# A change to a kernel

A Trainium2 kernel in Tile. Each change is traced through the code before it is run; then its result is given, and at the end why.

## The inputs

From the reference program:

~~~python
D_MODEL = 2048
BATCH = 1
SEQ = 256
DEPTH = 2
N_EVEN = (DEPTH + 1) // 2
N_ODD = DEPTH // 2
SSD_WIDTH = D_MODEL
SSD_HEAD_DIM = 64
SSD_HEADS = SSD_WIDTH // SSD_HEAD_DIM
SSD_GROUPS = 4
SSD_STATE = 128
SSD_CONV = 4
SSD_CHUNK = 256
SSD_CONV_DIM = SSD_WIDTH + 2 * SSD_GROUPS * SSD_STATE
ATT_HEADS = 16
ATT_HEAD_DIM = 128
ATT_WIDTH = ATT_HEADS * ATT_HEAD_DIM
MOBA_BLOCK = 256
MOBA_TOPK = 3
MOBA_Q_CHUNK = 64
ROPE_THETA = 500000.0
ROPE_DIM = ATT_HEAD_DIM // 4
_Z_END = SSD_WIDTH
_XBC_END = _Z_END + SSD_CONV_DIM
_DT_END = _XBC_END + SSD_HEADS
_Q_END = _DT_END + ATT_WIDTH
_K_END = _Q_END + ATT_WIDTH
_V_END = _K_END + ATT_WIDTH
IN0_WIDTH = _V_END + ATT_WIDTH
SPLITS0 = (_Z_END, _XBC_END, _DT_END, _Q_END, _K_END, _V_END)
MIX0_WIDTH = SSD_WIDTH + ATT_WIDTH
S5_WIDTH = D_MODEL
S5_GROUP = 16
S5_GROUPS = S5_WIDTH // S5_GROUP
S5_STATE = 64
S5_SCAN_CHUNK = 128
S5_C_STD = 0.5
DEEPNORM_ALPHA = (2 * DEPTH) ** 0.25
DEEPNORM_BETA = (8 * DEPTH) ** -0.25
~~~

The reference program's inputs, by name, type and shape:

~~~text
x: float32 [1, 256, 2048]
in0_w: float32 [1, 2048, 13344]
conv_w: float32 [1, 4, 3072]
conv_b: float32 [1, 3072]
dt_bias: float32 [1, 32]
a_log: float32 [1, 32]
ssd_d: float32 [1, 32]
ssd_norm_g: float32 [1, 2048]
out0_w: float32 [1, 4096, 2048]
in1_w: float32 [1, 2048, 4096]
s5_lam_re: float32 [1, 128, 64]
s5_lam_im: float32 [1, 128, 64]
s5_log_dt: float32 [1, 128]
s5_b_re: float32 [1, 128, 64, 16]
s5_b_im: float32 [1, 128, 64, 16]
s5_c_re: float32 [1, 128, 16, 64]
s5_c_im: float32 [1, 128, 16, 64]
s5_d: float32 [1, 2048]
glu_w: float32 [1, 2048, 4096]
out1_w: float32 [1, 2048, 2048]
ln_g: float32 [2, 2048]
ln_b: float32 [2, 2048]
~~~

## The kernel

This version passes the check below. Parts that the changes do not touch are left out, as marked.

~~~python
import math
from collections import deque
from contextlib import ExitStack
import numpy as np
import concourse.bass as bass
from concourse import mybir
F32 = mybir.dt.float32
F32R = mybir.dt.float32r
AF = mybir.ActivationFunctionType
OP = mybir.AluOpType
PSUM = bass.MemoryType.PSUM
DRAM = bass.MemoryType.DRAM
P = 128
S = 256
D = 2048
KT = D // P
UK = 2
CU = KT // UK
# ... lines 19 to 25 stand in the diff
NEG = -1e30
SCALE = 128.0 ** -0.5
MAGIC = 12582912.0
PI_C1 = 6.28125
PI_C2 = float(np.float16(2 * math.pi - PI_C1))
PI_C3 = 2 * math.pi - PI_C1 - PI_C2
PI_LIM = 3.1415925
SLOT = np.array([[8 * (q // 4) + 4 * (q % 2) + 2 * ((q // 2 % 2) ^ h) + q // 2 % 2 for q in range(64)] for h in range(2)])
DUP = np.concatenate([SLOT[:, 4 * b : 4 * b + 4].reshape(-1) for b in range(16)])
GORDER = [16 * h + p + 8 * i for h in range(8) for p in range(8) for i in range(2)]
CONST = {}
PARAM = {}
def _fields(table, spec):
    at = 0
    for name, n in spec:
        table[name] = (at, at + n)
        at += n
    return at
NCONST = _fields(CONST, [("ident", 128), ("causal", 256), ("tril", 128), ("smask", 4),
                         ("kmask", 16), ("sgn", 2), ("rope", 256)])
NPARAM = _fields(PARAM, [("convw", 96), ("convb", 24), ("normg", 16), ("ln0g", 16), ("ln0b", 16),
                         ("ssdd", 32), ("dtb", 1), ("alog", 1), ("s5d", 64)])
def _constants():
    c = np.zeros((P, NCONST), np.float32)
    def put(name, a):
        lo, hi = CONST[name]
        c[: a.shape[0], lo:hi] = a.reshape(a.shape[0], -1)
    i = np.arange(P)
    put("ident", np.eye(P, dtype=np.float32))
    causal = np.zeros((P, 256), np.float32)
    causal[:, 128:] = np.where(i[None, :] <= i[:, None], 0.0, NEG)
    put("causal", causal)
    put("tril", (i[None, :] >= i[:, None]).astype(np.float32))
    put("smask", (i[:, None] % 4 == np.arange(4)[None, :]).astype(np.float32))
    put("kmask", ((i[:, None] // 4) % 16 == np.arange(16)[None, :]).astype(np.float32))
    sg = np.where(i < 64, -1.0, 1.0).astype(np.float32)
    put("sgn", np.stack([sg, -sg], 1))
    inv = np.float32(500000.0) ** (-(np.arange(16, dtype=np.float32) * np.float32(2.0) / np.float32(32)))
    ang = np.arange(S, dtype=np.float32)[:, None] * inv[None, :].astype(np.float32)
    cos, sin = np.cos(ang).astype(np.float32).T, np.sin(ang).astype(np.float32).T
    one, zero = np.ones_like(cos), np.zeros_like(cos)
    put("rope", np.concatenate([cos, one, cos, one, sin, zero, -sin, zero], 0))
    return c
def _chunk(w):
    k, n = w.shape
    return w.reshape(k // (UK * P), UK, P, n // 512, 512).transpose(3, 0, 2, 1, 4).reshape(-1, P, UK * 512)
def _chunk4(w):
    k, n = w.shape
    return w.reshape(k // (4 * P), 4, P, n // 256, 256).transpose(3, 0, 2, 1, 4).reshape(-1, P, UK * 512)
def _blocks(w0, w1, order):
    w0, w1 = (w.reshape(KT // 2, 2, P, 512)[order] for w in (w0, w1))
    pairs = [[w0[:, 0], w1[:, 1]], [w0[:, 1], w1[:, 0]]]
    return np.stack([np.concatenate(p, 2) for p in pairs], 1).reshape(-1, P, UK * 512)
def _layout(inp):
    f = {k: np.asarray(v) for k, v in inp.items()}
    x = f["x"][0]
    a = {}
    a["consts"] = _constants()
    a["xt"] = np.ascontiguousarray(x.T.reshape(KT, P, S).transpose(1, 0, 2))
    a["xn"] = np.ascontiguousarray(x.reshape(2, P, 4, 512).transpose(2, 1, 0, 3))
    w = f["in0_w"][0]
    z, xs, b, c, dt = w[:, :2048], w[:, 2048:4096], w[:, 4096:4608], w[:, 4608:5120], w[:, 5120:5152]
    q, k, v, g = (w[:, 5152 + 2048 * i : 7200 + 2048 * i] for i in range(4))
    perm = np.concatenate([np.r_[0:16, 32:48, 16:32, 48:128] + 128 * h for h in range(16)])
    q, k = q[:, perm], k[:, perm]
    a["wdt"] = np.ascontiguousarray(dt.reshape(KT, P, 32).transpose(1, 0, 2))
    cols = [_chunk(b)] + [_chunk4(m) for m in (c, xs, z)]
    for h in range(4):
        cols += [(_chunk if i == 2 else _chunk4)(m[:, 512 * h : 512 * h + 512]) for i, m in enumerate((q, k, v, g))]
    a["wi0"] = np.concatenate(cols, 0)
    w = f["out0_w"][0].reshape(32, P, D)
    order = list(range(16, 28)) + list(range(16)) + list(range(28, 32))
    tail = list(range(16, 32)) + list(range(16))
    a["wo0"] = np.concatenate([_chunk(w[tail if c == 3 else order, :, 512 * c : 512 * c + 512].reshape(4096, 512)) for c in range(4)], 0)
    w = f["in1_w"][0]
    a["wi1"] = np.concatenate([_chunk(w[:, :512]), _chunk4(w[:, 512:2048]), _chunk(w[:, 2048:])], 0)
    gw = f["glu_w"][0]
    w = np.stack([gw[:, :512].reshape(D, 2, 256), gw[:, 2048:2560].reshape(D, 2, 256)], 2)
    first = [0, 1, 2, 3, 4, 5, 8, 9, 10, 11, 12, 13, 6, 7, 14, 15]
    w = _chunk(w.reshape(D, 1024))
    blocks = [_blocks(gw[:, 512 * g : 512 * g + 512], gw[:, 2048 + 512 * g : 2560 + 512 * g], STEPS) for g in (1, 2, 3)]
# ... lines 107 to 141 left out
def trunk(tc, io, out):
    nc = tc.nc
    V, A, G, T = nc.vector, nc.scalar, nc.gpsimd, nc.tensor
    count = [0]
    def nm(s):
        count[0] += 1
        return f"{s}_{count[0]}"
    with ExitStack() as top:
        enter = top.enter_context
        cst = enter(tc.tile_pool(name="cst", bufs=1))
        slot = enter(tc.tile_pool(name="slot", bufs=1))
        st = enter(tc.tile_pool(name="st", bufs=4))
        main = enter(tc.tile_pool(name="main", bufs=1, space=PSUM))
        dram = enter(tc.tile_pool(name="dram", bufs=1, space=DRAM))
# ... lines 156 to 181 left out
        def inline(engine):
            pin = ExitStack()
            if engine in line:
                pin.enter_context(tc.issue_after(line[engine].ins))
# ... lines 186 to 191 left out
        def split_high(n, raw, wh):
            with inline(A):
                ins = A.activation(wh, raw, AF.Copy)
# ... lines 195 to 197 left out
        def split(n, raw, wh, wl, high=None):
# ... lines 199 to 206 left out
        def split_to(i):
            while nsplit[0] <= min(i, len(units) - 1):
                n = nsplit[0]
                if n in early:
                    early.pop(n)()
                if n in special:
                    special.pop(n)(n)
                    continue
                raw = st.tile([P, UK, 512], F32, tag="raw", name=nm("raw"))
                if n == 0:
                    wh = st.tile([P, UK, 512], F32R, tag="wh", name=nm("wh"))
# ... lines 218 to 220 left out
                    for k in range(UK):
                        xpart(k)
                        chained(A, A.activation, wh[:, k, :], raw[:, k, :], AF.Copy)
# ... lines 224 to 227 left out
                if n == FIRST + 1:
                    for e in (nc.sync, A, V):
                        line.pop(e, None)
# ... lines 231 to 234 left out
                wh = pool.tile([P, UK, 512], F32R, tag=th, name=nm("wh"))
                wl = pool.tile([P, UK, 512], F32R, tag=tl, name=nm("wl"))
                split(n, raw, wh, wl)
        jobs = deque()
# ... lines 239 to 241 left out
        turnno = [0]
        def run(job):
            with ExitStack() as pin:
                for ins in splits.get(min(unit[0] + 2, nsplit[0] - 1), ()):
                    pin.enter_context(tc.issue_after(ins.ins))
                job()
        def pump(left):
            n = -(-len(jobs) // max(left, 1))
            for _ in range(n):
                run(jobs.popleft())
# ... lines 252 to 256 left out
        def drain():
            while jobs:
                run(jobs.popleft())
# ... lines 260 to 263 left out
        def banks():
            turnno[0] += 1
            return [main.tile([P, 512], F32, tag=f"m{turnno[0] % 2}{o}", name=nm("main")) for o in range(2)]
        def xmm(ps, o, wpair, j, hk, start, stop, cs=slice(0, 2 * S), acc=None):
# ... lines 268 to 274 left out
        def pairmm(ps, wpair, j, o, hk, start, stop, terms=(0, 1)):
# ... lines 276 to 284 left out
        def product_pairs(hl, wide=None):
            ps = wide or banks()
            nu = CU if wide else CU // 2
            for u in range(nu):
                split_to(unit[0] + 3)
                wpair = ready.pop(unit[0])
# ... lines 291 to 303 left out
        def joined(dst, p):
            A.activation(dst, p[:, S : 2 * S], AF.Copy)
            V.tensor_tensor(dst, p[:, 0:S], dst, op=OP.add)
        def wmm(ps, u, nu, hl, wpair, late=None):
# ... lines 308 to 324 left out
        def product(kind, hl, nu=CU, prelude=None, late=None):
            ps = banks()
            for u in range(nu):
# ... lines 328 to 330 left out
                wpair = ready.pop(unit[0])
# ... lines 332 to 341 left out
        def product_pair(hl, between, after):
            pss = [banks(), banks()]
            for lo, hi in ((0, CU - 2), (CU - 2, CU)):
                for n, ps in enumerate(pss):
                    for u in range(lo, hi):
                        split_to(unit[0] + 3)
                        wpair = ready.pop(unit[0])
                        for j in range(UK):
                            for o in range(2):
                                xmm(ps, o, wpair, j, hl(u * UK + j), u == 0 and j == 0, u == CU - 1 and j == UK - 1)
                        unit[0] += 1
                        pump(hi - 1 - u)
                    if hi == CU:
# ... lines 355 to 357 left out
        def product_apart(hl, nu, nk, after, mid=None, spare=None):
            ps = banks()
            for u in range(nu - nk):
                split_to(min(unit[0] + 3 + u, unit[0] + nu - u + 3))
                wpair = ready.pop(unit[0])
# ... lines 363 to 369 left out
            for o in range(2):
                parted = 2 if spare and o == 1 else 0
                for i in range(nk - parted):
                    split_to(min(base + i + 3, base + nk + 3))
                    u = nu - nk + i
                    with ExitStack() as pin:
                        if mid and o == 1 and i == nk - 2:
                            pin.enter_context(tc.issue_after(mid().ins))
# ... lines 378 to 392 left out
            for i in range(nk):
                ready.pop(base + i)
# ... lines 395 to 417 left out
        auxp = ax.enter_context(tc.tile_pool(name="auxp", bufs=4, space=PSUM))
        with ExitStack() as l0:
            wk = l0.enter_context(tc.tile_pool(name="wk", bufs=1))
            pp = l0.enter_context(tc.tile_pool(name="pp", bufs=1))
            def a4(shape, dt=F32):
                return wk.tile(shape, dt, tag="a4", bufs=6, name=nm("a4"))
            def b3(shape):
                return wk.tile(shape, F32, tag="b3", bufs=4, name=nm("b3"))
            def c2(shape):
                return wk.tile(shape, F32, tag="c2", bufs=3, name=nm("c2"))
            def xpiece(i):
                def go():
# ... lines 430 to 433 left out
                    f(A, A.activation, xh[:, ks, :], xr, AF.Copy)
# ... lines 435 to 438 left out
            for i in range(1, CU):
# ... lines 440 to 443 left out
            def xpart(k):
                xr = xr0[k]
                chained(A, A.activation, xh[:, k, :], xr, AF.Copy)
# ... lines 447 to 453 left out
            def dt_mm():
                wdt = a4([P, KT, 32])
                nc.sync.dma_start(wdt, io["wdt"])
                wdp = wk.tile([P, KT, 64], F32R, tag="a4", bufs=6, name="wdp")
                A.activation(wdp[:, :, 0:32], wdt, AF.Copy)
# ... lines 459 to 467 left out
            def dt_jobs():
                h = {}
                def soft1():
                    h["d"], h["e"] = ([cf0[0:32, r, 3072 + S * i : 3072 + S * i + S] for i in range(4)] for r in range(2))
                    sx, na, e, r = h["d"]
                    A.activation(na, hdt["p"][32:64, :], AF.Copy)
# ... lines 474 to 505 left out
                def turn():
# ... lines 507 to 512 left out
                    A.activation(dts.rearrange("p t h -> p (t h)"), px[:, 0:64], AF.Copy)
                    A.activation(cums.rearrange("p t h -> p (t h)"), px[:, 64:128], AF.Copy)
                return [soft1, soft2, series(7, 3), series(3, -1), soft4, cumsum, cumstore, turn]
            cw = PR("convw").rearrange("p (f k) -> p f k", k=4)
            cb = PR("convb")
            def conv_jobs(ps, ft, f0, acc):
# ... lines 519 to 528 left out
                jobs.extend([tap(f0 + o, p) for o, p in enumerate(ps)])
            def silu_job(dst, acc):
                jobs.append(lambda: A.activation(dst, acc, AF.Silu))
# ... lines 532 to 536 left out
            jobs.append(dt_mm)
# ... lines 538 to 541 left out
            for i in range(2):
                conv_jobs(product_pairs(xpair), 4, 2 * i, acc)
                if i == 0:
                    jobs.append(dts_todo.popleft())
# ... lines 546 to 548 left out
            def cb_job(gs):
                def go():
# ... lines 551 to 554 left out
                    for px, g in zip(pxs, gs):
                        V.tensor_tensor(cbm[:, g, 0:128], px[:, 0:128], C("tril"), op=OP.mult)
                        A.activation(cbm[:, g, 128:256], px[:, 128:256], AF.Copy)
# ... lines 558 to 598 left out
            def table_jobs():
# ... lines 600 to 604 left out
                def parts():
# ... lines 606 to 651 left out
                return [parts, norms, parts2, weights, power(1, 0, 0), power(2, 1, 0), signed] + [qpower(i) for i in (3, 2, 1, 0)]
# ... lines 653 to 676 left out
            def block_jobs(b):
# ... lines 678 to 683 left out
                def loads():
                    bc = h["bc"] = pp.tile([P, 4, 8, 16], F32, tag="bc", name=nm("bc"))
                    nc.sync.dma_start(bc.rearrange("p a g m -> p (a g m)"), io["s5bc"][b].rearrange("p a g m -> p (a g m)"))
                    bt = h["bt"] = pp.tile([P, 2, 4, 64], F32, tag="bt", bufs=2, name=nm("bt"))
                    nc.sync.dma_start(bt.rearrange("p r a n -> p (r a n)"), io["s5bt"][b])
                    lt = h["lt"] = pp.tile([P, 4, 2, 64], F32, tag="lt", bufs=2, name=nm("lt"))
# ... lines 690 to 693 left out
                def wides():
                    bc = h["bc"]
                    bb = h["bb"] = pp.tile([P, 8, 16, 4], F32, tag="bb", bufs=2, name=nm("bb"))
# ... lines 697 to 702 left out
                def fcs():
                    bc = h["bc"]
                    ft = h["ft"] = pp.tile([P, 8, 16, 4], F32, tag="ft", bufs=2, name=nm("ft"))
# ... lines 706 to 725 left out
                def pes():
                    pk = hk["pk"] = aux()
                    for n, d in enumerate((pend.pop(), h)):
# ... lines 729 to 735 left out
                def mts():
# ... lines 737 to 743 left out
                    A.activation(om.rearrange("p a m t -> p (a m t)"), hk["pk"], AF.Copy, scale=sm[:, 0:1])
# ... lines 745 to 755 left out
            dt_turn = dts_todo.pop()
            back.extend(dts_todo)
            back.extend([lambda: None, dt_turn, cb_job((0, 1)), cb_job((2, 3))])
            back.extend(trig_jobs() + table_jobs())
            goal[0] = unit[0] + 4 * CU
            xs = cf0[:, 0, :].rearrange("p (t n) -> p t n", t=2)
            held = deque()
            def xs_jobs(j):
# ... lines 764 to 767 left out
                def back():
# ... lines 769 to 771 left out
                    for t in (1, 0):
                        A.activation(xs[:, t, 512 * j : 512 * j + 512], pxs[t], AF.Copy)
                while held:
                    jobs.append(held.popleft())
# ... lines 776 to 783 left out
            def head_jobs(k):
# ... lines 785 to 825 left out
                rest = lambda: None
                return [rest, rest, decay, weigh, apply, comb] if b else [load, rest, decay, weigh]
# ... lines 828 to 852 left out
            for j in range(4):
                for i in range(2):
                    ps = product_pairs(xpair)
                    jobs.append(sumsilu(ps, sz[:, 4 * j + 2 * i : 4 * j + 2 * i + 2, :]))
                if j == 0:
                    jobs.extend(held)
                    goal[0] = unit[0] + 6 * CU
                    back.extend(skewed([head_jobs(k) for k in range(16)]))
# ... lines 861 to 863 left out
            def rope_jobs(dst):
# ... lines 865 to 875 left out
                for i in range(2):
                    jobs.append(rot(i, product_pairs(xpair)))
            def attn_jobs(g, qT, kT, v, sg):
                for hp in range(2):
                    hold = {}
                    def score(i, hp=hp, hold=hold):
                        def go():
                            h = 2 * hp + i
                            if i == 0:
                                hold["sn"] = b3([P, 2, 384])
                                hold["mx"] = wk.tile([P, 4], F32, tag="mx", bufs=2, name=nm("mx"))
                                hold["sm"] = wk.tile([P, 4], F32, tag="sm", bufs=2, name=nm("sm"))
# ... lines 888 to 900 left out
                    def turn(hold=hold):
# ... lines 902 to 912 left out
                        for i in (1, 0):
                            A.activation(pT[:, i, :], pxs[i][:, 0:384], AF.Copy)
                    def pv(hp=hp, hold=hold):
# ... lines 916 to 930 left out
                        A.activation(ybh[:, f : f + 2, :], sv, AF.Copy)
                        V.tensor_tensor(ybl[:, f : f + 2, :], sv, ybh[:, f : f + 2, :].bitcast(F32), op=OP.subtract)
                    jobs.extend([score(0), score(1), turn, pv])
            for g in range(4):
# ... lines 935 to 940 left out
                jobs.extend([lambda ps=ps, v=v, t=t: A.activation(v[:, t, :], ps[t], AF.Copy) for t in range(2)])
                if g == 0:
                    finish()
                    back.append(rms_job)
                    back.extend([scale_job(2 * f) for f in range(8)])
                    for b in range(16):
                        back.extend(block_jobs(b) + [phasor_job(b)])
                    goal[0] = unit[0] + 13 * CU + 6 * CU
                sg = a4([P, 4, S])
                for i in range(2):
                    ps = product_pairs(xpair)
                    jobs.append(sumsilu(ps, sg[:, 2 * i : 2 * i + 2, :]))
# ... lines 953 to 955 left out
            def ya_job(i):
                def go():
                    fs = slice(4 * i, 4 * i + 4)
                    A.activation(yah[:, fs, :], sz[:, fs, :], AF.Copy)
                    V.tensor_tensor(yal[:, fs, :], sz[:, fs, :], yah[:, fs, :].bitcast(F32), op=OP.subtract)
                return go
            for i in range(4):
                jobs.insert(3 * i, ya_job(i))
# ... lines 964 to 979 left out
            ps = product("x", mixhl, 2 * CU, prelude=lambda u: drain() if u == 4 else None)
            x1[0] = big("D", [P, 2, D])
            jobs.append(lambda ps=ps: res0(a4([P, 2, 512]), ps, 0, (0, 1)))
            for j in range(1, 3):
                ps = product("x", mixhl, 2 * CU)
                if j < 2:
                    jobs.append(lambda ps=ps, j=j: res0(a4([P, 2, 512]), ps, j, (0, 1)))
# ... lines 987 to 995 left out
        with ExitStack() as lt:
            tp = lt.enter_context(tc.tile_pool(name="tp", bufs=1))
            keep[0], keep[1] = tp, range(unit[0] + 2 * CU - NKEEP, unit[0] + 2 * CU)
            jobs.append(lambda ps=ps: res0(tp.tile([P, 2, 512], F32, tag="xr", name="xr2"), ps, 2, (0, 1)))
# ... lines 1000 to 1005 left out
            def turn(t, f0):
# ... lines 1007 to 1009 left out
                px = tail[t, f0] = aux()
                with inline(T):
                    end = line[T] = transpose4(px, [x1n[:, t, f * P : f * P + P] for f in range(f0, f0 + 4)])
                return end
            def shifted(t, f0, engine=A):
                px = tail[t, f0]
                vt = tail[t, f0] = tp.tile([P, 4, P], F32, tag="vt", bufs=2, name=nm("vt"))
                for i in range(4):
                    f = f0 + i
# ... lines 1019 to 1023 left out
            def parted(t, f0):
                pv = tail[t, f0].rearrange("p f (c s) -> p f s c", s=4)
                hv, lv = (x1t[n][:, f0 : f0 + 4, P * t : P * t + P].rearrange("p f (s c) -> p f s c", s=4) for n in "hl")
                chained(A, A.activation, hv, pv, AF.Copy)
# ... lines 1028 to 1037 left out
            def norm(t):
                chained(V, V.reciprocal, mr0[:, t, 2:3], mr0[:, t, 2:3])
                for i in range(2):
                    xv = x1n[:, t, 1024 * i : 1024 * i + 1024]
                    chained(V, V.tensor_scalar, xv, xv, mr0[:, t, 0:1], mr0[:, t, 2:3], op0=OP.subtract, op1=OP.mult)
# ... lines 1043 to 1048 left out
            def mid():
                for f in (0, 4, 8, 12):
                    end = turn(0, f)
                return end
            product_apart(tailhl, 2 * CU, NKEEP, after0, mid)
# ... lines 1054 to 1072 left out
            def x1part(ps, t, us):
                xh, xl = x1t["h"], x1t["l"]
                sl = slice(t * P, t * P + P)
                for u in us:
# ... lines 1077 to 1083 left out
                    if t == 1:
                        ready.pop(base + u)
            first1 = banks()
            x1part(first1, 0, range(5))
            turn(1, 0)
            turn(1, 4)
            x1part(first1, 0, (5, 6))
            turn(1, 8)
            turn(1, 12)
# ... lines 1093 to 1101 left out
            for u in range(CU):
                x1part(first1, 1, (u,))
                split_to(min(base + CU + u, base + CU + 3))
            unit[0] = base + CU
            line.pop(V)
            line.pop(A)
        ax.close()
        with ExitStack() as l1:
            wk = l1.enter_context(tc.tile_pool(name="wk1", bufs=2))
            scan = l1.enter_context(ExitStack())
            scanps = l1.enter_context(ExitStack())
            ws = scan.enter_context(tc.tile_pool(name="ws", bufs=2))
            sp = scanps.enter_context(tc.tile_pool(name="sp", bufs=1, space=PSUM))
            turnps = [lambda j: sp.tile([P, 2, 512], F32, tag=("dec", "enc")[j % 2], name=nm("turn"))[:, 0, :]]
            def w1(tag, shape, bufs=2, dt=F32):
                pool = ws if tag in ("ut", "um", "wt", "rt", "ys") else wk
                return pool.tile(shape, dt, tag=tag, bufs=bufs, name=nm(tag))
# ... lines 1119 to 1123 left out
            def u_first(ps):
                def go():
                    px = sp.tile([P, 2, 512], F32, tag="enc", name=nm("turn"))
                    uts = [w1("ut", [P, 2, S]) for i in range(2)]
                    for t in range(2):
                        row = w1(("p1", "p2")[t], [P, 2, 256]).rearrange("p a n -> p (a n)")
                        A.activation(row, ps[t], AF.Copy)
                        transpose4(px[:, t, :], [row[:, f * P : f * P + P] for f in range(4)])
                        pv = px[:, t, :].rearrange("p (f s c) -> p f s c", f=4, s=4)
                        for i in range(2):
                            uv = uts[i].rearrange("p f (s t c) -> p t f s c", s=4, t=2)
                            A.activation(uv[:, t], pv[:, 2 * i : 2 * i + 2], AF.Copy)
# ... lines 1136 to 1138 left out
            def u_sum(ps, ut):
                for o in range(2):
                    dst = folded(ut[:, o, :])
                    high, low = (ps[o][:, n : n + S].rearrange("p (t s c) -> p t s c", t=2, s=4) for n in (0, S))
                    A.activation(dst, low, AF.Copy)
# ... lines 1144 to 1241 left out
                at(t - 1, table)
                at(t - 2, load)
            def y_load(j):
                y5[j] = [w1("ut", [P, 2, S]) for i in range(2)]
                for i in range(2):
                    nc.gpsimd.dma_start(y5[j][i], halved(yd[j], i))
            def y_split(j):
                if j == 0:
                    yy = big("AB", [P, 2, KT, S], F32R)
                    y5["h"], y5["l"] = yy[:, 0], yy[:, 1]
                for i, t in ((i, t) for i in range(2) for t in range(2)):
                    fs = slice(4 * j + 2 * i, 4 * j + 2 * i + 2)
                    src = y5[j][i].rearrange("p f (s t c) -> p t f s c", s=4, t=2)[:, t]
                    hv, lv = (y5[n][:, fs, P * t : P * t + P].rearrange("p f (s c) -> p f s c", s=4) for n in "hl")
                    A.activation(hv, src, AF.Copy)
                    V.tensor_tensor(lv, src, hv.bitcast(F32), op=OP.subtract)
            for b in range(16):
                ssm(b)
                if b % 2 == 0:
                    at(2 * b - 2, lambda b=b: u_load(b // 2))
                if b % 4 == 3:
                    at(2 * b + 7, lambda b=b: y_load(b // 4))
                    at(2 * b + 10, lambda b=b: y_split(b // 4))
            sg1 = wk.tile([P, 2, D], F32, tag="sg1", bufs=1, name="sg1")
            for j in range(8):
                if j == 0:
                    jobs.append(u_first(first1))
                elif j < 4:
                    def half(ps, i, j=j):
                        ut = w1("ut", [P, 2, S])
                        u_sum(ps, ut)
                        u_store(ut, j, i)
                    for i in range(2):
                        ps = product_pairs(x1pair)
                        jobs.append(lambda ps=ps, i=i, f=half: f(ps, i))
                else:
                    ps = product("x", x1hl)
                    jobs.append(lambda ps=ps, j=j: [A.activation(sg1[:, t, 512 * j - 2048 : 512 * j - 1536], ps[t], AF.Silu) for t in range(2)])
                if j == 0:
                    back.extend([lambda fs=fs: [f() for f in fs] for t, fs in sorted(steps.items())])
                    goal[0] = unit[0] + 7*CU+10
            def y5hl(k):
                return (y5["h"], y5["l"]), k
            y2 = big("CF", [P, 2, KT, S], F32R)
            y2h, y2l = y2[:, 0], y2[:, 1]
            def turned_in(f0, rows):
                px = turnps[0](f0 // 2)
                with tc.issue_after(lastmm[0].ins):
                    transpose4(px, [rows[o][:, f * P : f * P + P] for f in range(2) for o in range(2)])
                pv = px.rearrange("p (f s c) -> p f s c", f=4, s=4)
                ho, lo = (y[:, f0 : f0 + 2, :].rearrange("p f (t c s) -> p (f t) s c", t=2, s=4) for y in (y2h, y2l))
                A.activation(ho, pv, AF.Copy)
                V.tensor_tensor(lo, pv, ho.bitcast(F32), op=OP.subtract)
            rest = lambda: None
            def residual(j, row):
                sl = slice(512 * j, 512 * j + 512)
                def part(r, op):
                    t = row()
                    nc.gpsimd.dma_start(t, lnrow(r)[:, sl])
                    xv = x1[:, :, sl]
                    return lambda: V.tensor_tensor(xv, xv, t.unsqueeze(1).to_broadcast([P, 2, 512]), op=op)
                return [part(0, OP.mult), part(1, OP.add)]
            def row1():
                return w1("p2", [P, 2, 256]).rearrange("p a n -> p (a n)")
            def glu_jobs(ps, j):
                d = {}
                def gate():
                    sb = w1("gt", [P, 2, 256])
                    t1 = d["t"] = w1("p1", [P, 2, 256])
                    for t in range(2):
                        A.activation(sb[:, t, :], ps[t][:, 256:512], AF.Sigmoid)
                    for t in range(2):
                        V.tensor_tensor(t1[:, t, :], ps[t][:, 0:256], sb[:, t, :], op=OP.mult)
                    V.tensor_tensor(t1, t1, sg1[:, :, 256 * j : 256 * j + 256], op=OP.mult)
                jobs.extend([gate, rest, rest, lambda: turned_in(2 * j, [d["t"][:, o, :] for o in range(2)])])
            def y2hl(k):
                return (y2h, y2l), k
            NF = len(FAST)
            more = {}
            def scanned():
# ... lines 1322 to 1329 stand in the diff
            def form_jobs():
                n = NF * 2 * S
                h = {}
                def whole():
                    h["x"] = more["x"].tile([P, NF, 2, 2, P], F32, name="fsum")
                    xv, hv, lv = (m.rearrange("p i f t n -> p (i f t n)") if m is h["x"] else
                                  m[:, 2 * FAST[0] : 2 * FAST[0] + 2 * NF, :].rearrange("p k n -> p (k n)") for m in (h["x"], y5["h"], y5["l"]))
                    V.tensor_tensor(xv, hv.bitcast(F32), lv.bitcast(F32), op=OP.add)
                def sums():
                    x = h["x"]
                    a11, a12, a21, a22 = x[:, :, 0, 0], x[:, :, 1, 0], x[:, :, 0, 1], x[:, :, 1, 1]
                    V.tensor_tensor(a22, a21, a22, op=OP.add)
                    V.tensor_tensor(a21, a11, a21, op=OP.subtract)
                    V.tensor_tensor(a11, a22, a11, op=OP.subtract)
                    V.tensor_tensor(a12, a12, a11, op=OP.subtract)
                def parts():
                    xv, hv, lv = (m.rearrange("p i f t n -> p (i f t n)") for m in (h["x"], more["f"][:, 0], more["f"][:, 1]))
                    A.activation(hv, xv, AF.Copy)
# ... lines 1348 to 1355 stand in the diff
                    lastraw[0] = nc.sync.dma_start(raw.rearrange("p k n -> p (k n)"), units[n])
                    if not second:
                        wh, wl = (st.tile([P, UK, 512], F32R, tag=t, name=nm(t)) for t in ("wh", "wl"))
                        raws[0] = raw
                        split(n, raw, wh, wl)
                        return
                    wh, wl = (fx.tile([P, 1, 512], F32R, tag=t, bufs=2, name=nm(t)) for t in ("bh", "bl"))
                    ra = raws[0]
                    ta, tb = (fx.tile([P, 2, 512], F32, tag="mix", bufs=2, name=nm("mix")) for _ in range(2))
                    V.tensor_tensor(ta, ra, raw[:, 1:2, :].to_broadcast([P, 2, 512]), op=OP.subtract)
                    V.tensor_tensor(tb[:, 0, :], ta[:, 1, :], ra[:, 0, :], op=OP.add)
                    V.tensor_tensor(tb[:, 1, :], raw[:, 0, :], tb[:, 0, :], op=OP.subtract)
                    got = [(wh, wl)]
                    A.activation(wh[:, 0, :], raw[:, 0, :], AF.Copy)
                    V.tensor_tensor(wl[:, 0, :], raw[:, 0, :], wh[:, 0, :].bitcast(F32), op=OP.subtract)
                    for t, pool, bufs in ((ta, fx, 2), (tb, st, 4)):
                        th, tl = (pool.tile([P, UK, 512], F32R, tag=tag, bufs=bufs, name=nm(tag)) for tag in ("wh", "wl"))
                        high = A.activation(th, t, AF.Copy)
                        low = V.tensor_tensor(tl, t, th.bitcast(F32), op=OP.subtract)
                        got.append((th, tl))
                    splits[n] = (high, low)
# ... lines 1377 to 1387 stand in the diff
                        ps[name] = (main if tags[name][0] == "m" else gp).tile([P, 512], F32, tag=tags[name], name=nm("main" if tags[name][0] == "m" else "more"))
                    (xh, xl), (wh, wl) = x, w
                    for i, (l, r) in enumerate(((xh, wh), (xh, wl), (xl, wh))):
                        lastmm[0] = T.matmul(ps[name], l, r, start=start and i == 0, stop=last and i == 2, skip_group_check=True)
                def act(k, t):
                    return [y5[n][:, k, t * P : t * P + P] for n in "hl"]
                def sub(w, j):
                    return [m[:, j, :] for m in w]
                t = {}
                def tile(tag):
                    return w1(tag, [P, 2, 256]).rearrange("p a n -> p (a n)")
                def middle():
                    t["1"], t["3"] = tile("p1"), tile("gt")
                    A.activation(t["1"], ps["1"], AF.Copy)
                    t["2"] = tile("p1")
                def middle1():
                    V.tensor_tensor(t["2"], ps["6"], t["1"], op=OP.add)
                    V.tensor_tensor(t["3"], t["2"], ps["5"], op=OP.subtract)
                def middle2():
# ... lines 1407 to 1414 stand in the diff
                    V.tensor_tensor(t["3"], ps["3"], t["3"], op=OP.add)
                    A.activation(t["3"], t["3"], AF.Sigmoid)
                    V.tensor_tensor(t["1"], ps["2"], t["1"], op=OP.add)
                    V.tensor_tensor(t["2"], ps["4"], t["2"], op=OP.add)
                def gate(o):
                    def go():
                        y, s = t["12"[o]], t["34"[o]]
                        V.tensor_tensor(s, s, sg1[:, o, 512 * g : 512 * g + 512], op=OP.mult)
                        V.tensor_tensor(y, y, s, op=OP.mult)
                    return go
                def half(i):
# ... lines 1426 to 1432 stand in the diff
                    if extra:
                        run(extra.popleft())
                    pump(2 * (CU - 1 - i) + 1 - k)
                for i, (pair, fast) in enumerate(zip(STEPS, kinds)):
                    split_to(unit[0] + 3)
                    x = {(k, o): act(2 * pair + k, o) for k in range(2) for o in range(2)}
                    count = dict.fromkeys("x324", 0)
                    if fast:
                        a, (b, ta, tb) = ready.pop(unit[0]), ready.pop(unit[0] + 1)
                        n = FAST.index(pair)
                        s = {(k, o): [forms[:, m, n, k, o, :] for m in range(2)] for k in range(2) for o in range(2)}
# ... lines 1444 to 1450 stand in the diff
                    else:
                        a = ready.pop(unit[0])
                        pa = [(name, int(name in "3x"), sub(a, int(name in "3x"))) for name in "x324"]
                        if i < CU - 1:
                            plain(i, x, pa)
                            used(i, 0)
                            split_to(unit[0] + 3)
                            b = ready.pop(unit[0])
                        else:
                            b = ready.pop(unit[0] + 1)
                        pb = [(name, 1 - int(name in "3x"), sub(b, int(name in "3x"))) for name in "x324"]
                        if i < CU - 1:
                            plain(i, x, pb)
                        else:
# ... lines 1465 to 1473 stand in the diff
                        run(middle2)
                    used(i, 1)
                end()
                jobs.extend([gate(0), rest, gate(1), rest, half(0), rest, half(1)])
            base = unit[0]
            for g in (1, 2, 3):
                for i, pair in enumerate(STEPS):
                    raws = [None]
                    for k in range(2):
                        if pair in FAST:
# ... lines 1484 to 1490 stand in the diff
            tp = l2.enter_context(tc.tile_pool(name="tp2", bufs=1))
            tpp = l2.enter_context(tc.tile_pool(name="tpp", bufs=1, space=PSUM))
            keep[0], keep[1] = tp, range(unit[0] + 2 * CU, unit[0] + 3 * CU)
            gb1 = big("AB", [P, 2, D])
            nc.gpsimd.dma_start(gb1[:, 0, :], lnrow(2))
            nc.gpsimd.dma_start(gb1[:, 1, :], lnrow(3))
            def res1(ps, j, t):
                dst = x1[:, t, 512 * j : 512 * j + 512]
                V.scalar_tensor_tensor(dst, dst, ALPHA, ps[t], op0=OP.mult, op1=OP.add)
                V.bn_stats(st1[:, t, j, :], dst)
            for j in range(3):
                if j == 1:
                    for i in (2, 3):
                        jobs.extend(residual(i, lambda: tp.tile([P, 512], F32, tag="row", bufs=2, name=nm("row"))))
                ps = product("x", y2hl, prelude=lambda u: split_to(unit[0] + 3 + u) if j == 2 else None) if j else first2
                for t in range(2):
                    jobs.append(lambda ps=ps, j=j, t=t: res1(ps, j, t))
            def whole(t):
                mr = mr1[:, t]
                def first():
                    res1(ps_t[t], 3, t)
                    norm_stats(st1[:, :, 0:4, :], mr1, t)()
                    V.scalar_tensor_tensor(mr[:, 3:4], mr[:, 0:1], -1.0, mr[:, 2:3], op0=OP.mult, op1=OP.mult)
                def piece(i):
                    def go():
                        sl = slice(576 * i, min(576 * i + 576, D))
                        xv = x1[:, t, sl]
                        if i == 3:
                            A.activation(xv, xv, AF.Identity, bias=mr[:, 3:4], scale=mr[:, 2:3])
                            G.tensor_tensor(xv, xv, gb1[:, 0, sl], op=OP.mult)
                            G.tensor_tensor(xv, xv, gb1[:, 1, sl], op=OP.add)
                        else:
                            V.scalar_tensor_tensor(xv, xv, mr[:, 0:1], gb1[:, 0, sl], op0=OP.subtract, op1=OP.mult)
                            V.scalar_tensor_tensor(xv, xv, mr[:, 2:3], gb1[:, 1, sl], op0=OP.mult, op1=OP.add)
                        (nc.sync if i % 2 else nc.scalar).dma_start(out[t * P : t * P + P, sl], xv)
                    return go
                return [first] + [piece(i) for i in (3, 0, 1, 2)]
            NB = 360
            NV = (640, 304, 384)
            xg = tp.tile([P, 2, NB], F32, name="xg")
            gn = tp.tile([P, 2, NB], F32, name="gn")
            def scaled_row(i):
                def go():
                    sl = slice(NB * i, NB * i + NB)
                    A.activation(gn[:, i, :], gb1[:, 0, sl], AF.Copy, scale=-1.0)
                    V.tensor_tensor(xg[:, i, :], x1[:, 1, sl], gb1[:, 0, sl], op=OP.mult)
                return go
            def last():
                t = 1
                mr = mr1[:, t]
                chain = []
                def then(f, *args, **kw):
                    with ExitStack() as pin:
                        if chain:
                            pin.enter_context(tc.issue_after(chain[-1].ins))
                        chain.append(f(*args, **kw))
                pf = [tpp.tile([P, 512], F32, name=f"tail{i}")[:, 0:NB] for i in range(2)]
                for i in range(2):
                    T.matmul(pf[i], ident, xg[:, i, :], start=True, stop=False)
                low, high = x1[:, t, 1536 : 1536 + S], x1[:, t, 1536 + S :]
                then(V.scalar_tensor_tensor, x1[:, t, 1536:], x1[:, t, 1536:], ALPHA, ps_t[t][t], op0=OP.mult, op1=OP.add)
                then(V.bn_stats, st1[:, t, 3, :], low)
                then(V.tensor_tensor, high, high, ps_t[t][2][:, S:], op=OP.add)
                then(V.bn_stats, st1[:, t, 4, :], high)
                then(V.bn_aggr, mr[:, 0:2], st1[:, t, :, :].rearrange("p a b -> p (a b)"))
                then(V.tensor_scalar, mr[:, 2:3], mr[:, 1:2], EPS, None, op0=OP.add)
                dg = tp.tile([P, 2, P], F32, name="dg")
                first = A.activation(dg[:, 0, :], ident, AF.Copy, scale=mr[:, 0:1])
                with tc.issue_after(first.ins):
                    root = A.activation(mr[:, 3:4], mr[:, 2:3], AF.Sqrt)
                with tc.issue_after(root.ins):
                    A.activation(dg[:, 1, :], ident, AF.Copy, scale=mr[:, 3:4])
                sls = [slice(2 * NB + sum(NV[:i]), 2 * NB + sum(NV[: i + 1])) for i in range(len(NV))]
                def centre(i):
                    xv = x1[:, t, sls[i]]
                    then(V.scalar_tensor_tensor, xv, xv, mr[:, 0:1], gb1[:, 0, sls[i]], op0=OP.subtract, op1=OP.mult)
                def rescale(i):
                    xv = x1[:, t, sls[i]]
                    then(V.scalar_tensor_tensor, xv, xv, mr[:, 2:3], gb1[:, 1, sls[i]], op0=OP.mult, op1=OP.add)
                    nc.sync.dma_start(out[t * P : t * P + P, sls[i]], xv)
# ... lines 1571 to 1580 left out
                for i in range(2):
                    sl = slice(NB * i, NB * i + NB)
                    A.activation(x1[:, t, sl], pf[i], AF.Copy, scale=mr[:, 2:3])
                    nc.scalar.dma_start(out[t * P : t * P + P, sl], x1[:, t, sl])
            ps_t = {}
            def after1(ps, t):
                ps_t[t] = ps
                if t == 0:
                    jobs.extend(whole(0) + [scaled_row(0), scaled_row(1)])
                else:
                    jobs.append(last)
            product_apart(y2hl, CU, CU, after1, spare=lambda: tpp.tile([P, 512], F32, name="part"))
# ... lines 1593 to 1607 left out
~~~

## The check

Each version is built for the chip and then run in the instruction-level simulator with its race detector on. The run must end, and the outputs must be finite and agree with the reference within bounds. A version can fail by a data race, a semaphore race, a deadlock, NaN or inf, wrong values, a read of memory that it has not written, or a refusal by the build. The simulator fills memory that was never written with NaN and refuses most reads of bytes that still belong to an earlier tile. Tile gives a tile its slot at its first write; tiles of one tag take their slots in the order in which the code first writes them, while other ready work may be reordered; a deadlock over slots is found when the kernel is built.

## Change 1, to the kernel above

~~~diff
--- before.py
+++ after.py
@@ -19,7 +19,7 @@
 ALPHA = 4.0 ** 0.25
 NKEEP = 6
 FAST = [2, 3]
-STEPS = [0, 1, 4, 2, 3, 5, 6, 7]
+STEPS = [0, 1, 4, 2, 5, 6, 3, 7]
 WARM0 = 10
 FIRST = 3
 EPS = 1e-5
@@ -1322,8 +1322,9 @@
                 finish()
                 scan.close()
                 scanps.close()
-                gp = more["p"] = l1.enter_context(tc.tile_pool(name="gp", bufs=1, space=PSUM))
-                turnps[0] = lambda j: gp.tile([P, 512], F32, tag="turn", name=nm("turn"))
+                more["p"] = l1.enter_context(tc.tile_pool(name="gp", bufs=1, space=PSUM))
+                set0 = more["s"] = 1 - turnno[0] % 2
+                turnps[0] = lambda j: main.tile([P, 512], F32, tag=f"m{1 - set0}{1 - j % 2}" if j else f"m{set0}1", name=nm("turn"))
                 more["f"] = l1.enter_context(tc.tile_pool(name="fa", bufs=1)).tile([P, 2, NF, 2, 2, P], F32R, name="forms")
                 more["x"] = l1.enter_context(tc.tile_pool(name="fx", bufs=1))
                 jobs.extend(form_jobs())
@@ -1348,8 +1349,7 @@
                     V.tensor_tensor(lv, xv, hv.bitcast(F32), op=OP.subtract)
                 return [whole, sums, parts]
             product_pair(y5hl, scanned, glu_jobs)
-            forms, fx, gp = more["f"], more["x"], more["p"]
-            set0 = 1 - turnno[0] % 2
+            forms, fx, gp, set0 = more["f"], more["x"], more["p"], more["s"]
             def fast_unit(raws, second):
                 def go(n):
                     raw = st.tile([P, UK, 512], F32, tag="raw", name=nm("raw"))
@@ -1377,11 +1377,11 @@
                     ready[n] = got
                     nsplit[0] += 1
                 return go
-            tags = {"1": f"m{set0}0", "x": f"m{set0}0", "5": f"m{set0}1", "6": f"m{1 - set0}0", "7": f"m{1 - set0}1", "2": "g0", "3": "g1", "4": "g2"}
+            tags = {"x": f"m{set0}0", "1": f"m{set0}1", "5": "g3", "6": f"m{1 - set0}0", "7": f"m{1 - set0}1", "2": "g0", "3": "g1", "4": "g2"}
             def glu_group(g, extra=()):
                 ps, extra = {}, deque(extra)
                 kinds = [k in FAST for k in STEPS]
-                f0, f1 = kinds.index(True), kinds.index(True) + NF - 1
+                f1 = max(i for i in range(CU) if kinds[i])
                 def mm(name, x, w, last):
                     start = name not in ps
                     if start:
@@ -1407,8 +1407,6 @@
                     t["4"] = tile("gt")
                     V.tensor_tensor(t["2"], t["2"], ps["7"], op=OP.add)
                     V.tensor_tensor(t["4"], t["2"], ps["5"], op=OP.subtract)
-                    if "x0" in t:
-                        V.tensor_tensor(t["4"], t["4"], t["x0"], op=OP.add)
                 def end():
                     V.tensor_tensor(t["4"], ps["x"], t["4"], op=OP.add)
                     A.activation(t["4"], t["4"], AF.Sigmoid)
@@ -1426,7 +1424,7 @@
                     return lambda: turned_in(4 * g + 2 * i, [t["12"[o]][:, 256 * i : 256 * i + 256] for o in range(2)])
                 def plain(i, x, unit_parts):
                     for name, k, w in unit_parts:
-                        mm(name, x[k, int(name in "4x")], w, (i == CU - 1 or name == "x" and i == f0 - 1) and count[name] == 1)
+                        mm(name, x[k, int(name in "4x")], w, i == CU - 1 and count[name] == 1)
                         count[name] += 1
                 def used(i, k):
                     unit[0] += 1
@@ -1444,7 +1442,7 @@
                         parts = [("1", x[0, 0], sub(a, 0)), ("3", s[1, 0], sub(a, 1)), ("2", x[1, 0], sub(b, 0)),
                                  ("5", s[1, 1], sub(ta, 0)), ("7", s[0, 1], sub(ta, 1)),
                                  ("6", s[0, 0], sub(tb, 0)), ("4", x[1, 1], sub(tb, 1))]
-                        for name, xv, w in sorted(parts, key=lambda p: ("3572641" if i == f0 > 0 else "1357264").index(p[0])):
+                        for name, xv, w in sorted(parts, key=lambda p: "1357264".index(p[0])):
                             mm(name, xv, w, i == f1 and name in "1567")
                         used(i, 0)
                         split_to(unit[0] + 3)
@@ -1465,9 +1463,6 @@
                             plain(i, x, [p for two in zip(pa, pb) for p in two])
                             used(i, 0)
                             split_to(unit[0] + 3)
-                    if i == f0 - 1:
-                        t["x0"] = fx.tile([P, 512], F32, tag="x0", name=nm("x0"))
-                        A.activation(t["x0"], ps.pop("x"), AF.Copy)
                     if i == f1:
                         middle()
                         run(middle1)
@@ -1484,7 +1479,6 @@
                             special[base + 16 * g - 16 + 2 * i + k] = fast_unit(raws, k)
             for g in (1, 2, 3):
                 glu_group(g)
-            turnno[0] += 1
             jobs.extend(residual(0, row1) + residual(1, row1))
             first2 = product("x", y2hl)
         with ExitStack() as l2:
~~~

### Trace

1. The diff, hunk by hunk.
 - `STEPS` becomes `[0, 1, 4, 2, 5, 6, 3, 7]`. It sets the weight order in `_blocks` and the step order in `glu_group`.
 - `scanned` computes `set0` early. `turnps[0]` moves from gp tag `turn` to `main` tags: `m{1-set0}{1-j%2}`, or `m{set0}1` for j = 0.
 - `fx`, `gp` and `set0` are taken from `more`.
 - `tags`: "x" in m{set0}0, "1" in m{set0}1, "5" in new tag g3. "6" stays in m{1-set0}0 and "7" in m{1-set0}1.
 - `f1` becomes the last fast step and `f0` goes.
 - `middle2` no longer adds `x0`.
 - `plain` stops "x" only at the last step.
 - The fast parts are always sorted by "1357264".
 - The `x0` copy and `ps.pop("x")` go.
 - `turnno[0] += 1` goes.

2. Step order. With `FAST = [2, 3]`, `kinds` is F, F, F, T, F, F, T, F, so the fast steps are i = 3 and i = 6 and `f1` = 6. The `special` units and `_blocks` both follow `STEPS`, so the weights stay matched. `n = FAST.index(pair)` gives 0 at i = 3 and 1 at i = 6. The sums agree.

3. PSUM space. `main` holds m00, m01, m10 and m11. `gp` holds g0, g1, g2 and g3. `ax`, `sp` and the old `turn` tag are not alive then. That makes 8 banks of 8, so it fits. It also means every transpose tile shares a bank with an accumulator.

4. Can "x" and "1" still disturb each other? Each has its own bank, and "x" runs from i = 0 to i = 7 with `start` once. `end` reads `ps["x"]`, which is no longer popped, so dropping `x0` loses nothing. "1", "5", "6" and "7" start at i = 3 and stop at i = 6 by `i == f1`, just before `middle`. Plain steps 4 and 5 touch only x, 3, 2 and 4. The arithmetic closes.

5. Parity of `set0`. `product_pair` has called `banks()` twice before either pass, so `turnno` is final whenever `scanned` runs. The first pair is in m{set0}* and the second in m{1-set0}*. The exact call of `between` is left out. The j = 0 transposes go to m{set0}1, whose accumulator is read by `gate` of j = 0, queued earlier. The j = 1 ones go to m{1-set0}0, read by `gate` of j = 1, also earlier. Both follow their readers.

6. Group 1. From `glu_jobs(…, 1)` four jobs remain: gate, rest, rest, turned_in. `used(0,0)` pumps with left = 15, so one job goes per use, and the transposes come at `used(1,1)`. "6" is first written at i = 3, later. No conflict in group 1.

7. End of group 1. `used(7,1)` calls `pump(0)`, and `max(left, 1)` empties the queue. Then seven jobs are added: gate(0), rest, gate(1), rest, half(0), rest, half(1).

8. Group 2, by hand, where `pump(2*(CU-1-i)+1-k)` takes ceil(len/left):
 - (0,0): ceil(7/15) = 1, gate(0).
 - (0,1): ceil(6/14) = 1, rest.
 - (1,0): ceil(5/13) = 1, gate(1).
 - (1,1): rest.
 - (2,0): ceil(3/11) = 1, half(0).
 - (2,1): ceil(2/10) = 1, rest.
 - (3,0): half(1).
 The tail of `pump` is left out. The printed loop alone takes from `jobs` at this rate.

9. Banks of the halves. half(0) calls `turned_in(4)`, so j = 2 and the tag is m{1-set0}1, at (2,0). "7" of group 2 is written at i = 3, after it in code. That one is in order.
 half(1) calls `turned_in(6)`, so j = 3 and the tag is m{1-set0}0, the bank of "6". At i = 3 the loop over "1357264" calls `mm("6", …)` before `used(i, 0)`. So the tile "6" of group 2 is first written before the transpose tile of half(1).

10. Is that only a delay? Tiles of one tag are first written in code order, so half(1)'s tile waits for the release of "6" of group 2. The only reader of that tile is `middle1`: `V.tensor_tensor(t["2"], ps["6"], t["1"], op=OP.add)`. It runs in code at i = 6. Matmuls of steps 4 to 6 may be scheduled ahead of the blocked transposes, since `issue_after(lastmm[0].ins)` only orders the transposes behind an earlier matmul. PE order alone would therefore not stop them.

11. What does `middle1` need? `t["1"]` of group 2, written by `A.activation(t["1"], ps["1"], AF.Copy)`, and `t["2"]`. Both come from `w1("p1", …)` with `bufs=2`. The two p1 slots are held by `t["1"]` and `t["2"]` of group 1. half(1) of group 1 reads columns 256 to 511 of both: `[t["12"[o]][:, 256 * i : 256 * i + 256] for o in range(2)]`. Neither slot is released until those transposes have run.

12. The cycle is closed: half(1) transposes (group 1) need bank m{1-set0}0; that bank needs `middle1` of group 2 to read "6"; `middle1` needs a p1 slot through `middle`; the p1 slot needs the half(1) transposes. No reordering breaks it, as both tag orders are fixed. Before the change the transposes had the tag `turn` in `gp`, whose release depended only on the earlier transposes' copies. The late seventh job was harmless then.

13. Could another p1 user free it? The residual rows use p2, and `gt` does not matter here. `glu_jobs` used p1 before group 1 and is done. Nothing breaks the cycle.

14. Remaining places. After group 3, `product("x", y2hl)` calls `banks()`, which with the increment removed gives m{set0}*. Those held "x" and "1", read by `end` and `middle`, while the transposes of group 3 sit in m{1-set0}*. That is ordered by tile releases. "5" in g3 is read by VectorE in `middle1` and `middle2`, one PSUM tensor input each, which is legal.

15. Weighing. The numbers, flags and bank total hold. The cycle between the PSUM slot of "6" and the p1 slots in group 2 is certain on every schedule and comes up when the kernel is built, before any value is computed. The forecast is a deadlock over slots.

Verdict before the run: it deadlocks (chance of passing: 7 in 100).

### Result

The version deadlocked.

~~~text
DeadlockException: Deadlock detected!
Tile AB_2085_12595 (needed by I-12596, InstDMACopy from kernel.py::1489) is waiting for a slot of tag 'AB' of pool 'slot' (bufs=1); all of that tag's slots are held by AB_1603_9930.
Tile p2_2055_12413 (needed by I-12414, InstDMACopy from kernel.py::1300) is waiting for a slot of tag 'p2' of pool 'wk1' (bufs=2); all of that tag's slots are held by p2_2053_12409, p2_2054_12411.
Tile turn_1941_11878 (needed by I-11879, InstMatmult from kernel.py::398) is waiting for a slot of tag 'm10' of pool 'main' (bufs=1); all of that tag's slots are held by main_1940_11871.
Tile p1_1969_12009 (needed by I-12011, InstActivation from kernel.py::1401) is waiting for a slot of tag 'p1' of pool 'wk1' (bufs=2); all of that tag's slots are held by p1_1895_11660, p1_1897_11663.
Tile main_1982_12066 (needed by I-12067, InstMatmult from kernel.py::1391) is waiting for a slot of tag 'm00' of pool 'main' (bufs=1); all of that tag's slots are held by main_1908_11717.
Tile more_1983_12070 (needed by I-12071, InstMatmult from kernel.py::1391) is waiting for a slot of tag 'g1' of pool 'gp' (bufs=1); all of that tag's slots are held by more_1909_11721.
Tile more_1984_12074 (needed by I-12075, InstMatmult from kernel.py::1391) is waiting for a slot of tag 'g0' of pool 'gp' (bufs=1); all of that tag's slots are held by more_1910_11725.
Tile more_1985_12078 (needed by I-12079, InstMatmult from kernel.py::1391) is waiting for a slot of tag 'g2' of pool 'gp' (bufs=1); all of that tag's slots are held by more_1911_11729.
Tile wh_1987_12086 (needed by I-12088, InstActivation from kernel.py::194) is waiting for a slot of tag 'wh' of pool 'st' (bufs=4); all of that tag's slots are held by wh_1967_12005, wh_1974_12020, wh_1977_12050, wh_1980_12062.
Tile more_2012_12209 (needed by I-12210, InstMatmult from kernel.py::1391) is waiting for a slot of tag 'g3' of pool 'gp' (bufs=1); all of that tag's slots are held by more_1938_11860.
[cut]
~~~

## Trying a fix

Steps 8 to 12 found it: `turn_1941` (m10, with `set0` = 0) waits behind `main_1940`, group 2's "6"; `p1_1969` waits for group 1's p1_1895 and p1_1897. A repair must run `half(1)` before step 3; dropping the `rest` between the halves supplies that.

~~~diff
--- before.py
+++ after.py
@@ -1470,5 +1470,5 @@
                     used(i, 1)
                 end()
-                jobs.extend([gate(0), rest, gate(1), rest, half(0), rest, half(1)])
+                jobs.extend([gate(0), rest, gate(1), rest, half(0), half(1)])
             base = unit[0]
             for g in (1, 2, 3):
~~~

Six jobs leave at one per `used` call, so `half(1)` runs at (2,1), before "6" is first written at step 3; its m10 tile then waits only for the previous "6", already read by `middle1`. After group 3 ten jobs remain, and `first2` uses the other bank set, m00 and m01. The left-out tail of `pump` and a second fault hidden by the deadlock are the remaining risks; the bank total is unchanged. Chance of passing: 86 in 100.

The patched version passed the check.

The run confirms that with six jobs the build finds an order and the values agree with the reference; it was not run on a chip. The patch cures the fault: `half(1)` is written at (2,1), before "6" at step 3. It gives up the empty turn between `half(0)` and `half(1)` and no part of the change. The place (2,1) rests on one job per `used` call, which the left-out tail of `pump` could alter; the passing run does not print the order. Running `half(1)` before step 3 is one repair and not a must: four p1 slots in place of two would, if the memory holds them, cut the same circle at `middle`; that was not run.

## Why change 1 failed

The rule that decides the case is the stated slot order: tiles of one tag are first written in code order. A queued job's tile takes its place where `pump` runs the job, not where the job was queued. Once transposes and an accumulator share a tag, the job count therefore settles which comes first.

On a chip. The build stops while the instructions are being ordered, so no program exists and nothing reaches a chip.

The trace in hindsight. The forecast was right, and for the right cause. Steps 8 and 9 decided it, and steps 10 to 12 closed the circle. One side remark is off: step 13 says that `glu_jobs` used p1 "before group 1", while by step 6 its last four jobs run within group 1; they are still done before group 2, so nothing changes. Step 8 rested on the left-out tail of `pump`; the failing run bears out its order. Step 5 left the place of the `between` call open; the result does not settle it directly, though `m10` fits `set0` = 0. The value claims in steps 2 and 4 are not tested by the failing build; the patched version keeps those lines and meets the check.

To carry over. When the tile of a queued job shares a tag with other tiles, run the job queue unit by unit to see which tile is first written. Where the shared tag has one slot (`bufs=1`), a queued tile that comes second waits; if a reader of the tile before it needs, directly or through other work, a slot whose tile the queued job still has to read, and all slots of that slot's tag are held so that no other can come free, the wait is a deadlock.
